# A change to a kernel

A Trainium2 kernel in Tile. Each change is traced through the code before it is run; then its result is given, and at the end why.

## The inputs

From the reference program:

~~~python
D_MODEL = 1024
BATCH = 1
SEQ = 256
DEPTH = 1
MEM_LEN = 256
CHUNK = 64
ML_HEADS = 4
ML_DV = D_MODEL // ML_HEADS
ML_DQK = ML_DV // 2
ML_QK_W = ML_HEADS * ML_DQK
ML_V_W = ML_HEADS * ML_DV
GDN_DK = 128
GDN_DV = 128
GDN_QK_HEADS = D_MODEL // GDN_DK
GDN_V_HEADS = 2 * GDN_QK_HEADS
GDN_QK_W = GDN_QK_HEADS * GDN_DK
GDN_V_W = GDN_V_HEADS * GDN_DV
GDN_CONV_CH = 2 * GDN_QK_W + GDN_V_W
CONV_K = 4
XA_HEADS = 4
XA_DH = D_MODEL // XA_HEADS
N_EXPERTS = 32
TOP_K = 4
D_EXPERT = D_MODEL
SWIGLU_LIMIT = 7.0
SWIGLU_ALPHA = 1.702
MOE_BLOCK = 256
DN_ALPHA = (2 * DEPTH) ** 0.25
DN_BETA = (8 * DEPTH) ** -0.25
LN_EPS = 1e-5
RMS_EPS = 1e-6
IN_SPLITS = (ML_QK_W, ML_QK_W, ML_V_W, ML_V_W, 2 * ML_HEADS,
             GDN_CONV_CH, GDN_V_W, GDN_V_HEADS, GDN_V_HEADS, D_MODEL, D_MODEL)
IN_W = sum(IN_SPLITS)
kernel_name = 'hybrid_mlstm_gdn_xattn_moe_deepnorm'
~~~

The reference program's inputs, by name, type and shape:

~~~text
x: float32 [1, 256, 1024]
mem: float32 [1, 256, 1024]
ln_in_g: float32 [1024]
ln_in_b: float32 [1024]
w_in: float32 [1, 1024, 11304]
ml_gate_bias: float32 [1, 8]
ml_norm_g: float32 [1, 1024]
gdn_conv_w: float32 [1, 4, 4096]
gdn_a_log: float32 [1, 16]
gdn_dt_bias: float32 [1, 16]
gdn_norm_g: float32 [1, 128]
w_branch_ml: float32 [1, 1024, 1024]
w_branch_gdn: float32 [1, 2048, 1024]
w_mix_out: float32 [1, 1024, 1024]
ln1_g: float32 [1, 1024]
ln1_b: float32 [1, 1024]
xa_wq: float32 [1, 1024, 1024]
xa_wk: float32 [1, 1024, 1024]
xa_wv: float32 [1, 1024, 1024]
xa_wo: float32 [1, 1024, 1024]
ln2_g: float32 [1, 1024]
ln2_b: float32 [1, 1024]
w_router: float32 [1, 1024, 32]
b_router: float32 [1, 32]
w_gu: float32 [1, 32, 1024, 2048]
b_gu: float32 [1, 32, 2048]
w_dn: float32 [1, 32, 1024, 1024]
b_dn: float32 [1, 32, 1024]
ln3_g: float32 [1, 1024]
ln3_b: float32 [1, 1024]
~~~

## The kernel

This version passes the check below. Parts that the changes do not touch are left out, as marked.

~~~python
from contextlib import ExitStack
import concourse.bass as bass
import concourse.tile as tile
from concourse import mybir
from concourse._compat import with_exitstack
F32 = mybir.dt.float32
F32R = mybir.dt.float32r
BF16 = mybir.dt.bfloat16
I32 = mybir.dt.int32
U32 = mybir.dt.uint32
AF = mybir.ActivationFunctionType
OP = mybir.AluOpType
AX = mybir.AxisListType
PSUM = bass.MemoryType.PSUM
DRAM = bass.MemoryType.DRAM
S = 256
D = 1024
KT = 8
CH = 64
NCH = S // CH
HQ = 8
HV = 16
MH = 4
NE = 32
CAP = 64
ALPHA = 2.0 ** 0.25
NEG = -1.0e30
RING = 20
ORD = "vmvvmvvmvvmvmmmm"
JY = 2
FILL = ["", "", "0", "gu", ""]
IY = 4
KD = (1, 1)
KQ = ((0, 1), (1, 1), (2, 1), (0, 0), (3, 1), (1, 0), (2, 0), (3, 0))
DS = 6
LN1Y = 2
GM_PRE = 3
R0 = 2
LY = 2
LY0 = 2
LY1 = 1
RY = [1, 0, 1, 2, 1, 1]
LK = 2
# ... lines 44 to 46 left out
    def __init__(self, w2d, r0, c0, x, tm=False, first=True, last=True, evac=None, before=None, after=None):
        self.w2d, self.r0, self.c0, self.x, self.tm = w2d, r0, c0, x, tm
        self.first, self.last, self.evac, self.before, self.after = first, last, evac, before, after
        self.ps, self.half_evac = None, None
@with_exitstack
def tile_layer(ctx: ExitStack, tc: tile.TileContext, A, out, stop=None):
# ... lines 53 to 57 left out
    const = ctx.enter_context(tc.tile_pool(name="const", bufs=1))
    keep = ctx.enter_context(tc.tile_pool(name="keep", bufs=1))
    dram = ctx.enter_context(tc.tile_pool(name="dram", bufs=1, space=DRAM))
    pctx = ctx.enter_context(ExitStack())
    psum = pctx.enter_context(tc.tile_pool(name="psum", bufs=1, space=PSUM))
    sm = ctx.enter_context(tc.tile_pool(name="small", bufs=2))
    rctx = ctx.enter_context(ExitStack())
    wpool = rctx.enter_context(tc.tile_pool(name="wpool", bufs=1, side="right"))
    act1 = rctx.enter_context(tc.tile_pool(name="act1", bufs=6, side="right"))
    tmp = rctx.enter_context(tc.tile_pool(name="tmp", bufs=9, side="right"))
    lctx = ctx.enter_context(ExitStack())
    act2 = lctx.enter_context(tc.tile_pool(name="act2", bufs=9))
    mk_pool = lctx.enter_context(tc.tile_pool(name="mix_small", bufs=1))
    def ps_proj(name):
        return psum.tile([128, 512], F32, name=name, tag="pp", bufs=3)
    def ps_misc(name):
        return psum.tile([128, 512], F32, name=name, tag="pt", bufs=5)
    def a1(shape, dt, name):
        return act1.tile(shape, dt, name=name, tag="a1")
    def a2(shape, dt, name):
        return act2.tile(shape, dt, name=name, tag="a2")
    def t2(shape, name, dt=F32):
        return tmp.tile(shape, dt, name=name, tag="t2")
    def bcast_row(dst, ap1d):
        nc.gpsimd.dma_start(dst, bass.AP(tensor=ap1d.tensor, offset=ap1d.offset, ap=[[0, 128], [1, D]]))
    def dump(t):
        nc.sync.dma_start(out[0].rearrange("(t p) d -> p t d", p=128), t)
    blocks = []
    sides = []
    def load(b, by_cols=False):
        b.raw = wpool.tile([128, KT, 256], F32, name="w_raw", tag="w_raw", bufs=2)
        b.hi, b.lo = [], []
        for c in range(2 if by_cols else 0):
            cs = slice(c * 128, (c + 1) * 128)
            nc.sync.dma_start(b.raw[:, :, cs],
                              b.w2d[b.r0:b.r0 + D, b.c0 + c * 128:b.c0 + (c + 1) * 128].rearrange("(k p) c -> p k c", p=128))
        for kh in range(0 if by_cols else 2):
            r0 = b.r0 + kh * 512
            nc.sync.dma_start(b.raw[:, 4 * kh:4 * kh + 4],
                              b.w2d[r0:r0 + 512, b.c0:b.c0 + 256].rearrange("(k p) c -> p k c", p=128))
    def split_part(b, c):
        if b.tm:
            shape, raw = [128, 4, 256], b.raw[:, 4 * c:4 * c + 4]
        else:
            shape, raw = [128, KT, 128], b.raw[:, :, c * 128:(c + 1) * 128]
        sp = wpool.tile([128, 2] + shape[1:], F32R, name="w_sp", tag="w_sp", bufs=4)
        hi, lo = sp[:, 0], sp[:, 1]
        nc.scalar.copy(hi, raw)
        nc.vector.tensor_sub(lo, raw, hi)
        b.hi.append(hi)
        b.lo.append(lo)
    def half(b, c, ks=None):
        xh, xl = b.x
        if b.ps is None:
            if b.last and not b.half_evac:
                b.ps = ps_proj("ps_proj").rearrange("p (c t) -> p c t", c=2)
            else:
# ... lines 115 to 117 left out
        for k in ks or range(KT):
            st, sp = b.first and k == 0, b.last and k == KT - 1
            if b.tm:
                wh, wl = b.hi[k // 4][:, k % 4], b.lo[k // 4][:, k % 4]
# ... lines 122 to 129 left out
    def step_sides():
        for g in list(sides):
            try:
                next(g)
            except StopIteration:
                sides.remove(g)
    def drain(g):
        if g in sides:
            for _ in g:
                pass
            sides.remove(g)
    def spawn(g):
        sides.append(g)
        try:
            next(g)
        except StopIteration:
            sides.remove(g)
        return g
    def run_blocks(seq, ahead=()):
        full = list(seq) + list(ahead)
        def get(i):
            return full[i] if i < len(full) else None
        prev = None
        for i, b in enumerate(seq):
            for c in range(2):
                if c == 0:
                    for j in (i, i + 1, i + 2):
                        nb = get(j)
                        if nb is not None and not hasattr(nb, "raw"):
                            load(nb)
                    while len(b.hi) < 2:
                        split_part(b, len(b.hi))
                nb = get(i + 1)
                while nb is not None and len(nb.hi) < (2 if nb.tm else c + 1):
                    split_part(nb, len(nb.hi))
                if c == 0 and b.before:
                    b.before()
                if not b.first and c == 0:
                    b.ps = full[i - 1].ps if i else prev_ps
                half(b, c)
                step_sides()
                if c == 0 and prev is not None and prev.last and prev.evac:
                    spawn(prev.evac(prev.ps))
                    prev = None
                if b.half_evac:
                    b.half_evac(b.ps[c], c)
            prev = b
        if prev is not None and prev.evac:
            spawn(prev.evac(prev.ps))
    def evac_now(gen):
        for _ in gen:
            pass
    ident = const.tile([128, 128], F32, name="ident")
    imj = const.tile([128, 128], F32, name="imj")
    nc.gpsimd.iota(imj, pattern=[[1, 128]], base=0, channel_multiplier=-1, allow_small_or_imprecise_dtypes=True)
    nc.vector.tensor_scalar(ident, imj, 0.0, None, op0=OP.is_equal)
    ones = const.tile([128, 128], F32, name="ones")
    nc.vector.memset(ones, 1.0)
    eps_ln = const.tile([128, 1], F32, name="eps_ln")
    nc.vector.memset(eps_ln, 1e-5)
    eps_rms = const.tile([128, 1], F32, name="eps_rms")
    nc.vector.memset(eps_rms, 1e-6)
    mt = a1([128, 2, D], F32, "mem_t")
    for c in range(2):
        for t in range(2):
            nc.sync.dma_start(mt[:, t, c * 512:(c + 1) * 512], mem2[t * 128:(t + 1) * 128, c * 512:(c + 1) * 512])
    hres = keep.tile([128, 2, D], F32, name="hres")
    def affine_col(dst, src, g, b, on_act):
        if on_act:
            nc.scalar.activation(dst, src, AF.Identity, bias=b, scale=g)
        else:
            nc.vector.tensor_scalar(dst, src, g, b, op0=OP.mult, op1=OP.add)
    def transpose_split(src, hi, lo, gb=None):
        for kp in range(KT // 2):
# ... lines 204 to 208 left out
            h = ps
            if gb is not None:
                h = t2([128, 2, S], "hT")
                for k in range(2):
# ... lines 213 to 217 left out
    def gen_affine(gb, g, b, n):
        bcast_row(gb[:, 0], g)
        bcast_row(gb[:, 1], b)
        for _ in range(n):
            yield
        for t in range(2):
            yield
            nc.vector.tensor_mul(hres[:, t], hres[:, t], gb[:, 0])
            yield
            nc.vector.tensor_add(hres[:, t], hres[:, t], gb[:, 1])
    def small_params():
        P = {}
# ... lines 230 to 232 left out
        rb = P["rb"] = mk_pool.tile([128, 2], F32, name="rb")
        nc.gpsimd.memset(rb, 0.0)
        def col(dst, ap, off, n, step):
            nc.gpsimd.dma_start(dst, bass.AP(tensor=ap.tensor, offset=ap.offset + off, ap=[[step, n], [1, 1]]))
# ... lines 237 to 241 left out
        P["smif"] = mk_pool.tile([128, KT, 8], F32, name="smif")
        P["sgab"] = mk_pool.tile([128, KT, 32], F32, name="sgab")
# ... lines 244 to 251 left out
    P = small_params()
# ... lines 253 to 256 left out
    mask128 = mk_pool.tile([128, 128], F32, name="mask128")
    nc.vector.tensor_scalar(mask128, imj, 0.0, NEG, op0=OP.is_lt, op1=OP.mult)
    mask_t = mk_pool.tile([128, CH], F32, name="mask_t")
    mask_n = mk_pool.tile([128, CH], F32, name="mask_n")
# ... lines 261 to 264 left out
    sel_m = mk_pool.tile([MH, MH, 128], F32, name="sel_m")
    nc.vector.tensor_copy(sel_m, ident[:MH, :MH][:, :, None].to_broadcast([MH, MH, 128]))
    sel_p = a2([16, HQ, 2, 64], F32, "sel_p")
    r16 = mk_pool.tile([16, 2, HQ], F32, name="r16")
    nc.vector.tensor_copy(r16, ident[:16, :16].rearrange("r (p h) -> r p h", p=2))
    nc.vector.tensor_copy(sel_p, r16.rearrange("r p h -> r h p")[:, :, :, None].to_broadcast([16, HQ, 2, 64]))
    rst = mk_pool.tile([96, 2, 3, HQ], F32, name="rst")
# ... lines 272 to 274 left out
    sgn = mk_pool.tile([128, 1], F32, name="sgn")
# ... lines 276 to 288 left out
    kT_d = dram.tile([128, KT * S], F32, name="kT_d")
    C = {}
    def gen_ln_in():
        st = sm.tile([128, 2, 2, 6], F32, name="ln_st0")
        mv = sm.tile([128, 2, 4], F32, name="ln_mv0")
        for _ in range(LY0):
            yield
        for t in range(2):
            for i in range(2):
                nc.vector.bn_stats(st[:, t, i], hres[:, t, i * 512:(i + 1) * 512])
            nc.vector.bn_aggr(mv[:, t, 0:2], st[:, t])
        nc.scalar.activation(mv[:, :, 2], mv[:, :, 1], AF.Sqrt, bias=eps_ln)
        nc.vector.reciprocal(mv[:, :, 3], mv[:, :, 2])
        for _ in range(LY1):
            yield
        for t in range(2):
            nc.vector.tensor_scalar(hres[:, t], hres[:, t], mv[:, t, 0:1], mv[:, t, 3:4], op0=OP.subtract, op1=OP.mult)
        pg = ps_misc("ps_gbin")
        nc.tensor.transpose(pg[:, :16], P["gb_r"], ident[:16, :16])
        gbc = mk_pool.tile([128, 16], F32, name="gbc_in")
        nc.vector.tensor_copy(gbc, pg[:, :16])
        for _ in range(LY):
            yield
        for i, _ in enumerate(transpose_split(hres, hT_hi, hT_lo, gbc)):
            if i % LK == LK - 1:
                yield
    def ev_xk(u):
        def f(ps):
            nc.scalar.copy(kT_sp[:, 2 * u:2 * u + 2], ps)
            if u == 3:
                nc.gpsimd.dma_start(kT_d, kT_sp.rearrange("p k t -> p (k t)"))
            return
            yield
        return f
    def gen_rows0():
        fac = C["fac"] = mk_pool.tile([128, 1], F32, name="fac")
# ... lines 325 to 331 left out
        cw = C["cw"] = mk_pool.tile([128, 4, 32], F32, name="cw")
        nc.vector.tensor_copy(cw, pv[:, 0:128].rearrange("p (j t) -> p j t", j=4))
        ng = C["ng"] = mk_pool.tile([128, 9], F32, name="ng")
# ... lines 335 to 337 left out
    def gen_rows():
# ... lines 339 to 344 left out
        stack = C["stack"] = mk_pool.tile([96, S], F32, name="stack")
        nc.vector.memset(stack, 0.0)
        L = slice(64, 112)
        R = a2([128, 8, S], F32, "row_tmp")
        rows, sp_u, sp_w, sp_l, cum, dmul = (R[:, i] for i in range(6))
        li = R[0:MH, 6]
        bcum = R[0:MH, 7]
        nc.vector.tensor_scalar(rows[L], ps[L, :S], rb[L, 0:1], sgn[L], op0=OP.add, op1=OP.mult)
        nc.vector.tensor_scalar(li, ps[0:4, :S], rb[0:4, 0:1], None, op0=OP.add)
        nc.scalar.activation(sp_w[L], rows[L], AF.Abs)
        nc.scalar.activation(sp_u[L], sp_w[L], AF.Exp, scale=-1.0)
        nc.vector.memset(dmul, 1.0)
        for c in range(NCH):
            nc.vector.memset(dmul[96:128, c * CH:c * CH + 1], 0.0)
        nc.vector.tensor_scalar(sp_w[L], sp_u[L], 1.0, None, op0=OP.add)
        for _ in range(RY[0]):
            yield
        nc.scalar.activation(sp_l[L], sp_w[L], AF.Ln)
        nc.vector.scalar_tensor_tensor(sp_u[L], sp_w[L], 1.0, sp_u[L], op0=OP.subtract, op1=OP.subtract)
        nc.vector.reciprocal(sp_w[L], sp_w[L])
        for _ in range(RY[1]):
# ... lines 366 to 372 left out
        for _ in range(RY[2]):
# ... lines 374 to 378 left out
        for _ in range(RY[3]):
# ... lines 380 to 386 left out
        gcol = C["gcol"] = mk_pool.tile([128, NCH, 3, HQ], F32, name="gcol")
        nc.vector.tensor_copy(gcol, pg)
        edec = C["edec"] = mk_pool.tile([128, NCH, HQ], F32, name="edec")
        nc.vector.tensor_sub(edec, gcol[:, :, 2], gcol[:, :, 0])
        nc.scalar.activation(edec, edec, AF.Exp)
        egam = C["egam"] = mk_pool.tile([128, NCH, HQ], F32, name="egam")
        nc.scalar.activation(egam, gcol[:, :, 0], AF.Exp)
        for _ in range(RY[4]):
# ... lines 395 to 398 left out
        mc = C["mc"] = mk_pool.tile([MH, S], F32, name="mc")
# ... lines 400 to 402 left out
        for _ in range(RY[5]):
# ... lines 404 to 413 left out
        egt = C["egt"] = mk_pool.tile([128, NCH, HV], F32, name="egt")
        nc.scalar.activation(egt, pe1, AF.Exp)
        mflo = C["mflo"] = mk_pool.tile([128, 2, MH], F32, name="mflo")
        nc.scalar.activation(mflo, pc[:, :, 1], AF.Exp, scale=-1.0)
        mcol = C["mcol"] = mk_pool.tile([128, 2, MH], F32, name="mcol")
# ... lines 419 to 443 left out
    ss = mk_pool.tile([128, NCH, 16], F32, name="ss")
    sel16 = mk_pool.tile([128, 31], F32, name="sel16")
    nc.gpsimd.memset(sel16, 0.0)
    nc.gpsimd.memset(sel16[:, 15:16], 1.0)
    b2 = mk_pool.tile([128, NCH, HQ], F32, name="b2")
    begam = mk_pool.tile([128, NCH, HQ], F32, name="begam")
    rbeta = mk_pool.tile([128, NCH, HQ], F32, name="rbeta")
    def conv_taps(ps, ch0):
        cw = C["cw"]
        y = t2([128, 2, S], "cv_y")
        for c in range(2):
            nc.scalar.activation(y[:, c], ps[:, c], AF.Copy, scale=cw[:, 3, ch0 + c:ch0 + c + 1])
        for j in range(1, 4):
            for c in range(2):
                nc.vector.scalar_tensor_tensor(y[:, c, j:], ps[:, c, :S - j], cw[:, 3 - j, ch0 + c:ch0 + c + 1],
                                               y[:, c, j:], op0=OP.mult, op1=OP.add)
        return y
# ... lines 461 to 508 left out
    def gen_kk():
        e_t, e_n, gcol = C["e_t"], C["e_n"], C["gcol"]
        yield
        t = sm.tile([128, NCH, HQ], F32, name="b2_t")
# ... lines 513 to 530 left out
    def gen_inv():
        a_n = C["e_n"]
        an2 = a_n.rearrange("p h c j -> p (h c) j")
        a_d = dram.tile([4, 32, 32, 32], F32, name="a_d")
# ... lines 535 to 544 left out
        for _ in range(4):
# ... lines 546 to 557 left out
        xt_d = dram.tile([4, 32, 32, 32], F32, name="xt_d")
        x_d = dram.tile([2, 32, 32, 32], F32, name="x_d")
# ... lines 560 to 570 left out
        for _ in range(IY):
# ... lines 572 to 610 left out
    oss = mk_pool.tile([128, NCH, HQ], F32, name="oss")
    def gen_scan():
# ... lines 613 to 616 left out
        for c in range(NCH):
            V = {}
            def key_state(g):
                gs = slice(4 * g, 4 * g + 4)
                p = ps_misc("ps_ks").rearrange("p (h d) -> p h d", h=4)
                for k in range(4):
                    for par in range(2):
                        nc.tensor.matmul(p[par * 64:par * 64 + 64, k], kq[g][:, k, c, 0], st[:, 4 * g + k, par],
                                         start=True, stop=True)
                t1 = t2([128, 4, 128], "sc_t")
                nc.vector.tensor_mul(t1, p, begam[:, c, gs][:, :, None].to_broadcast([128, 4, 128]))
                nc.vector.tensor_sub(vP[g][:, :, c], vP[g][:, :, c], t1)
# ... lines 629 to 688 left out
        t = sm.tile([128, NCH, HQ], F32, name="os_t")
# ... lines 690 to 704 left out
    M = {}
    def ev_mqk(u):
        def f(ps):
            if "qk" not in M:
                M["qk"] = a1([128, 2, MH, S], F32, "mqk")
            nc.scalar.activation(M["qk"][:, u // 2, 2 * (u % 2):2 * (u % 2) + 2], ps, AF.Copy,
                                 scale=1.0 if u < 2 else 128.0 ** -0.5)
            return
            yield
        return f
    def ev_mv(u):
        def f(ps):
            if "v" not in M:
                M["v"] = a1([128, 2, MH, 256], F32, "mvt")
            nc.scalar.copy(M["v"][:, :, u], ps)
            return
            yield
        return f
    def gen_mlstm():
        mqk, mvt, mc, mcol, mflo = M["qk"], M["v"], C["mc"], C["mcol"], C["mflo"]
        hm = M["h"] = a1([128, 2, D], F32, "hm")
        v4 = mk_pool.tile([128, 3, MH, 2], F32, name="ml_v")
        E = {}
# ... lines 728 to 774 left out
    def ev_gm(u):
        def f(ps):
            if "gm" not in M:
                M["gm"] = a1([128, KT, S], F32, "gm")
            nc.scalar.activation(M["gm"][:, 2 * u:2 * u + 2], ps, AF.Sigmoid)
            return
            yield
        return f
# ... lines 783 to 804 left out
    def ev_yml(u):
        def f(ps):
            m = M["gm"][:, 2 * u:2 * u + 2]
            nc.vector.tensor_mul(m, m, ps)
            return
            yield
        return f
    og = []
    def ev_gz(u):
        def f(ps):
            drain(C["scan"])
            if len(og) <= u // 4:
                og.append((a2([128, KT, S], F32R, f"og_hi{u // 4}"), a2([128, KT, S], F32R, f"og_lo{u // 4}")))
            sg = t2([128, 2, S], "gate_s")
            nc.scalar.activation(sg, ps, AF.Silu)
            hi, lo = og[u // 4]
            ks = slice(2 * (u % 4), 2 * (u % 4) + 2)
            nc.vector.tensor_mul(sg, sg, C["oT"][u // 4][:, ks])
            yield
            nc.scalar.copy(hi[:, ks], sg)
            nc.vector.tensor_sub(lo[:, ks], sg, hi[:, ks])
        return f
    mT = []
    def ev_gg(u):
        def f(ps):
            if "gg" not in M:
                M["gg"] = a1([128, 4, 2, S], F32, "gg")
            nc.scalar.activation(M["gg"][:, u], ps, AF.Sigmoid)
            return
            yield
        return f
    def ev_yg(u):
        def f(ps):
            if not mT:
                mT.extend([a1([128, KT, S], F32R, "mT_hi"), a1([128, KT, S], F32R, "mT_lo")])
            sg = M["gg"][:, u]
            ks = slice(2 * u, 2 * u + 2)
            for c in range(2):
                nc.vector.tensor_mul(sg[:, c], sg[:, c], ps[c])
            nc.vector.tensor_add(sg, sg, M["gm"][:, ks])
            nc.scalar.copy(mT[0][:, ks], sg)
            nc.vector.tensor_sub(mT[1][:, ks], sg, mT[0][:, ks])
            return
            yield
        return f
    LN = {}
    def ev_res(which, u):
        def f(ps, t=slice(0, 2)):
            if which not in LN:
                LN[which] = (sm.tile([128, 2, 4, 6], F32, name=f"ln_st{which}"), sm.tile([128, 2, 4], F32, name=f"ln_mv{which}"))
            cs = slice(u * 256, (u + 1) * 256)
            nc.vector.scalar_tensor_tensor(hres[:, t, cs], hres[:, t, cs], ALPHA, ps, op0=OP.mult, op1=OP.add)
            for i in (range(2) if isinstance(t, slice) else [t]):
                nc.vector.bn_stats(LN[which][0][:, i, u], hres[:, i, cs])
            return
            yield
        return f
    def ev_norm(which):
        def f(ps, t):
            for _ in ev_res(which, 3)(ps, t):
                pass
            st, mv = LN[which]
            nc.vector.bn_aggr(mv[:, t, 0:2], st[:, t])
            nc.scalar.activation(mv[:, t, 2:3], mv[:, t, 1:2], AF.Sqrt, bias=eps_ln)
            nc.vector.reciprocal(mv[:, t, 3:4], mv[:, t, 2:3])
            nc.vector.tensor_scalar(hres[:, t], hres[:, t], mv[:, t, 0:1], mv[:, t, 3:4], op0=OP.subtract, op1=OP.mult)
        return f
# ... lines 872 to 897 left out
    for i, _ in enumerate(transpose_split(mt, memT_hi, memT_lo)):
# ... lines 899 to 906 left out
    def start_kk():
        def g():
            yield from gen_kk()
            yield from gen_inv()
            while C.get("v_done", 0) < HQ:
                yield
            yield from gen_scan()
        C["scan"] = spawn(g())
    conv[10].before = start_kk
    def start_decay():
        spawn(gen_decay())
# ... lines 918 to 943 left out
    XA = {}
    def gen_mem2():
        mt2 = a1([128, 2, D], F32, "mem_t2")
        nc.gpsimd.dma_start(mt2, mem2.rearrange("(t p) d -> p t d", p=128))
        XA["m_hi"] = a1([128, KT, S], F32R, "memT2_hi")
        XA["m_lo"] = a1([128, KT, S], F32R, "memT2_lo")
        for _ in range(3):
            yield
        yield from transpose_split(mt2, XA["m_hi"], XA["m_lo"])
# ... lines 953 to 963 left out
    late = ctx.enter_context(tc.tile_pool(name="late", bufs=1, reuse_waits="tile"))
    ring1 = ctx.enter_context(tc.tile_pool(name="ring1", bufs=6, reuse_waits="tile"))
    xctx = ctx.enter_context(ExitStack())
    xa2 = xctx.enter_context(tc.tile_pool(name="xa2", bufs=3, reuse_waits="tile"))
    def ax(shape, dt, name):
        return xa2.tile(shape, dt, name=name, tag="ax")
    W = {"n": 0, "pool2": None, "t": {}}
    def load_expert_tile():
        n = W["n"]
        if n >= NE * 12:
            return
        W["n"] += 1
        e, i = divmod(n, 12)
        r = n if n < RING - 1 else (list(range(8)) + [RING - 1] + list(range(8, RING - 1)))[(n - RING + 1) % RING]
        if r < 6:
            w = ring1.tile([128, 2 * D], F32, name="ew1", tag="ew1")
        elif r < 12:
            w = a1([128, 2 * D], F32, "ew2")
        elif r < 14:
            w = wpool.tile([128, 2 * D], F32, name="ew3", tag="w_raw", bufs=2)
        elif r < 18:
            w = wpool.tile([128, 2 * D], F32, name="ew4", tag="w_sp", bufs=4)
        else:
            w = W["pool2"].tile([128, 2 * D], F32, name="ew5", tag="ew5")
        if i < 8:
            nc.sync.dma_start(w, A["w_gu"][0, e, i * 128:(i + 1) * 128, :])
        else:
            k = i - 8
            for q in range(2) if n == NE * 12 - 1 else [slice(0, 2)]:
                nc.sync.dma_start(w.rearrange("p (k c) -> p k c", k=2)[:, q],
                                  A["w_dn"][0, e, k * 256:(k + 1) * 256, :].rearrange("(k p) c -> p k c", p=128)[:, q])
        W["t"][e, i] = w
    gbr = late.tile([32, 128], F32, name="gbr")
    for i, nm in enumerate(("ln1_g", "ln1_b", "ln2_g", "ln2_b")):
        nc.gpsimd.dma_start(gbr[8 * i:8 * i + 8], A[nm].rearrange("o (k p) -> (o k) p", p=128))
    gbc = late.tile([128, 32], F32, name="gbc")
    wr = late.tile([128, KT, NE], F32, name="wr")
    nc.gpsimd.dma_start(wr, A["w_router"][0].rearrange("(k p) e -> p k e", p=128))
    br = late.tile([1, NE], F32, name="br")
    nc.gpsimd.dma_start(br, A["b_router"])
    bgu = late.tile([128, 512], F32, name="bgu")
    for g in range(4):
        nc.gpsimd.dma_start(bgu[g * 32:(g + 1) * 32], A["b_gu"][0, :, g * 512:(g + 1) * 512])
    bdn = late.tile([128, 512], F32, name="bdn")
# ... lines 1008 to 1010 left out
    io32 = late.tile([128, NE], F32, name="io32")
    nc.gpsimd.iota(io32, pattern=[[1, NE]], base=0, channel_multiplier=0, allow_small_or_imprecise_dtypes=True)
    io64 = late.tile([128, CAP], F32, name="io64")
    nc.gpsimd.iota(io64, pattern=[[1, CAP]], base=1, channel_multiplier=0, allow_small_or_imprecise_dtypes=True)
    tri = late.tile([128, 128], BF16, name="tri")
    nc.vector.tensor_scalar(tri, imj, 0.0, None, op0=OP.is_gt)
    ones_b = late.tile([128, 128], BF16, name="ones_b")
    nc.vector.memset(ones_b, 1.0)
    def affine2(dst, src, k, on_act):
        affine_col(dst, src, gbc[:, 16 + k:17 + k], gbc[:, 24 + k:25 + k], on_act)
    def gen_ln1():
        pg2 = ps_misc("ps_g2")
        nc.tensor.transpose(pg2[:, :32], gbr, ident[:32, :32])
        nc.vector.tensor_copy(gbc, pg2[:, :32])
        hi = XA["h_hi"] = a1([128, KT, S], F32R, "h1T_hi")
        lo = XA["h_lo"] = a1([128, KT, S], F32R, "h1T_lo")
        for _ in range(LN1Y):
            yield
        yield from transpose_split(hres, hi, lo, gbc)
        kT = XA["kT"] = a1([128, KT, S], F32, "kT")
        nc.gpsimd.dma_start(kT.rearrange("p k t -> p (k t)"), kT_d)
        yield from gen_affine(ax([128, 2, D], F32, "ln1_gb"), A["ln1_g"], A["ln1_b"], 6)
    RT = {}
    def gen_router():
        wrg = RT["w"] = late.tile([128, KT, NE], F32, name="wrg")
# ... lines 1036 to 1040 left out
        rb = RT["b"] = late.tile([1, NE], F32, name="rbias")
# ... lines 1042 to 1048 left out
    def ev_xv(u):
        def f(ps):
            if "v" not in XA:
                XA["v"] = a1([128, 2, D], F32, "xv")
            nc.scalar.copy(XA["v"][:, :, u * 256:(u + 1) * 256], ps)
            return
            yield
        return f
    def attention(hd, q):
        kT = XA["kT"]
        if "o" not in XA:
            XA["o"] = (ax([128, KT, S], F32R, "xoT_hi"), ax([128, KT, S], F32R, "xoT_lo"))
        pss = ps_misc("ps_xs").rearrange("p (t m) -> p t m", t=2)
        pb = t2([128, 2, S], "x_p")
        v4 = sm.tile([128, 2, 4], F32, name="x_v")
# ... lines 1064 to 1068 left out
        for t in range(2):
            nc.scalar.activation(pb[:, t], pss[:, t], AF.Exp, bias=v4[:, t, 0:1], accum_out=v4[:, t, 1:2])
        nc.vector.reciprocal(v4[:, :, 2], v4[:, :, 1])
        for t in range(2):
            nc.vector.tensor_scalar(pb[:, t], pb[:, t], v4[:, t, 2:3], None, op0=OP.mult)
# ... lines 1074 to 1089 left out
    def ev_xq(u):
        def f(ps):
            q = t2([128, 2, S], "x_q")
            nc.scalar.activation(q, ps, AF.Copy, scale=1.0 / 16.0)
            yield
            yield from attention(u, q)
        return f
# ... lines 1097 to 1099 left out
    def fetch(to):
        def f():
            if W["n"] < to:
                load_expert_tile()
        return f
    def fetch_all(to):
        def f():
            while W["n"] < to:
                load_expert_tile()
        return f
    for b in xv_b + xq_b:
        b.before = fetch(6)
# ... lines 1112 to 1114 left out
    run_blocks(xv_b[:3], att[:2])
    while "kT" not in XA:
        next(g_ln1)
    for b in xq_b:
# ... lines 1119 to 1122 left out
    for b in wo_b[:2]:
        b.ps = [(ps_proj if b is wo_b[0] else ps_misc)("ps_proj%d" % c)[:, :256] for c in range(2)]
    load(wo_b[2])
    fetch_all(10)()
# ... lines 1127 to 1160 left out
    moe = ctx.enter_context(tc.tile_pool(name="moe", bufs=1, reuse_waits="tile"))
    W["pool2"] = ctx.enter_context(tc.tile_pool(name="ring4", bufs=2, reuse_waits="tile"))
    zT = W["pool2"].tile([128, KT, S], F32, name="zT", tag="ew5")
    fetch_all(RING - 1)()
    def m2(shape, name, dt=F32):
        return tmp.tile(shape, dt, name=name, tag="t2")
    z = hres
    def to_zT(t, ps2):
        for kq in range(2):
            ps = ps2[kq].rearrange("p (k t) -> p k t", k=4)
            for k in range(4):
                kk = 4 * kq + k
                nc.tensor.transpose(ps[:, k], z[:, t, kk * 128:(kk + 1) * 128], ident)
            (nc.vector.tensor_copy if t and kq else nc.scalar.copy)(zT[:, 4 * kq:4 * kq + 4, t * 128:(t + 1) * 128], ps)
    def logits(t, ps):
        nc.tensor.matmul(ps[:, :NE], ones[0:1, :], RT["b"], start=True, stop=False)
        for k in range(KT):
            nc.tensor.matmul(ps[:, :NE], zT[:, k, t * 128:(t + 1) * 128], RT["w"][:, k], start=False, stop=k == KT - 1)
        return ps[:, :NE]
# ... lines 1180 to 1182 left out
    psum = ctx.enter_context(tc.tile_pool(name="psum2", bufs=1, space=PSUM, reuse_waits="tile"))
    pacc = [[psum.tile([128, 512], F32, name=f"pacc{t}{n}") for n in range(2)] for t in range(2)]
    def ps_x(name):
        return psum.tile([128, 512], F32, name=name, tag="px", bufs=2)
    def ps_gu(name):
        return psum.tile([128, 512], F32, name=name, tag="pgu", bufs=2)
    top = moe.tile([128, 2, 8], F32, name="top")
    tix = moe.tile([128, 2, 8], U32, name="tix")
    oh4 = moe.tile([128, 2, 4, NE], F32, name="oh4")
    rtb = moe.tile([128, 2, NE], BF16, name="rtb")
    def residual(t, n):
        for k in range(4):
            nc.tensor.matmul(pacc[t][n][:, k * 128:(k + 1) * 128], zT[:, 4 * n + k, t * 128:(t + 1) * 128],
                             RT["dg"][n][:, k], start=k == 0, stop=False, skip_group_check=True)
    def gu_bias(e, i):
        w = ps_gu("ps_u" if i else "ps_g")
        for n in range(2):
            g = 2 * i + n
            nc.tensor.matmul(w[n * 64:n * 64 + 64],
                             ident[g * 32:(g + 1) * 32, g * 32 + e:g * 32 + e + 1].to_broadcast([NE, CAP]),
                             bgu[g * 32:(g + 1) * 32], start=True, stop=False,
                             tile_position=(g * 32, n * 64))
        return w
    gu0 = []
    def fill(i):
        for c in FILL[i]:
            if c in "gu":
                gu0.append(gu_bias(0, "gu".index(c)))
            else:
                residual(*divmod(int(c), 2))
# ... lines 1213 to 1217 left out
    for t in range(2):
        nc.vector.max(top[:, t], lg[t])
        nc.vector.max_index(tix[:, t], top[:, t], lg[t])
        nc.vector.tensor_tensor(oh4[:, t], io32[:, None, :].to_broadcast([128, 4, NE]),
                                tix[:, t, 0:4][:, :, None].to_broadcast([128, 4, NE]), op=OP.is_equal)
        with nc.allow_low_precision("counts of 0 and 1"):
            nc.vector.tensor_reduce(rtb[:, t], oh4[:, t].rearrange("p k e -> p e k"), axis=AX.X, op=OP.add)
    fill(2)
    pp = ps_x("ps_pos")[:, :3 * NE].rearrange("p (t e) -> p t e", t=3)
# ... lines 1227 to 1231 left out
    pos = moe.tile([128, 2, NE], F32, name="pos")
    nc.vector.scalar_tensor_tensor(pos, pp[:, 0:2], 1.0, rtb, op0=OP.add, op1=OP.mult)
    EB = 2
    XG = {}
    def gather(b, part=slice(0, EB)):
        if b not in XG:
            XG[b] = (moe.tile([128, 2, EB, CAP], F32, name="oh"), moe.tile([128, KT, EB, CAP], F32, name="xg"))
# ... lines 1239 to 1253 left out
    cnt = moe.tile([128, NE], F32, name="cnt")
# ... lines 1255 to 1258 left out
    w4 = moe.tile([128, 2, 4], F32, name="w4")
    wsum = moe.tile([128, 2, 2], F32, name="wsum")
    nc.vector.tensor_tensor(w4, top[:, :, 0:4], top[:, :, 0:1].to_broadcast([128, 2, 4]), op=OP.subtract)
    nc.scalar.activation(w4, w4, AF.Exp)
    nc.vector.tensor_reduce(wsum[:, :, 0], w4, axis=AX.X, op=OP.add)
    nc.vector.reciprocal(wsum[:, :, 1], wsum[:, :, 0])
    nc.vector.tensor_mul(w4, w4, wsum[:, :, 1:2].to_broadcast([128, 2, 4]))
    for t in range(2):
        nc.vector.tensor_mul(oh4[:, t], oh4[:, t], w4[:, t][:, :, None].to_broadcast([128, 4, NE]))
    gate = moe.tile([128, 2, NE], F32, name="gate")
    nc.vector.tensor_reduce(gate, oh4.rearrange("p t k e -> p t e k"), axis=AX.X, op=OP.add)
    ov = moe.tile([128, NE], F32, name="ov")
    nc.vector.tensor_scalar(ov, cnt, float(CAP), None, op0=OP.is_gt)
    zr32 = moe.tile([128, NE], F32, name="zr32")
    nc.vector.memset(zr32, 0.0)
    rank = moe.tile([128, NE], F32, name="rank")
    nc.vector.tensor_tensor_scan(rank, zr32, ov, 0.0, op0=OP.add, op1=OP.add)
    nov = moe.tile([1, 1], I32, name="nov")
    nc.vector.tensor_copy(nov, rank[0:1, NE - 1:NE])
    gov = moe.tile([128, 2, NE], F32, name="gov")
    nc.vector.scalar_tensor_tensor(gov, pos, float(CAP), gate, op0=OP.is_gt, op1=OP.mult)
    def gates_transposed():
        pgt = ps_x("ps_gT")
        gT = m2([128, S], "gT")
        g2 = m2([128, 2, 2, 64], "g2")
        nc.vector.memset(g2, ALPHA)
        nc.vector.tensor_copy(g2[:, :, :, 0:NE], gate[:, :, None, :].to_broadcast([128, 2, 2, NE]))
        for t in range(2):
            nc.tensor.transpose(pgt[:, t * 128:(t + 1) * 128], g2[:, t].rearrange("p a e -> p (a e)"), ident)
        nc.vector.tensor_copy(gT, pgt[:, :S])
        return gT
    def swiglu(pg, pu):
        g = m2([128, 512], "sw_g")
        nc.vector.tensor_scalar(g, pg, 7.0, None, op0=OP.min)
        sg = m2([128, 512], "sw_s")
        nc.scalar.activation(sg, g, AF.Sigmoid, scale=1.702)
        u = m2([128, 512], "sw_u")
        nc.vector.tensor_scalar(u, pu, 7.0, -7.0, op0=OP.min, op1=OP.max)
        nc.vector.scalar_tensor_tensor(g, u, 1.0, g, op0=OP.add, op1=OP.mult)
        nc.vector.tensor_mul(g, g, sg)
        return g
    def combine(e, ct, y):
        for t in range(2):
            for n in range(2):
                q = slice(n * 64, n * 64 + 64)
                nc.tensor.matmul(pacc[t][n], ct[q, t * 128:(t + 1) * 128], y[q], start=False, stop=e == NE - 1,
                                 skip_group_check=True)
    st3 = moe.tile([128, 2, 2, 6], F32, name="ln_st3")
    mv3 = moe.tile([128, 2, 2], F32, name="ln_mv3")
    sd3 = moe.tile([128, 4], F32, name="ln_sd3")
    def ln3_stats():
        for t in range(2):
            for n in range(2):
                nc.vector.bn_stats(st3[:, t, n], pacc[t][n])
            nc.vector.bn_aggr(mv3[:, t], st3[:, t])
        nc.scalar.activation(sd3[:, 0:2], mv3[:, :, 1], AF.Sqrt, bias=eps_ln)
        nc.vector.reciprocal(sd3[:, 0:2], sd3[:, 0:2])
        nc.vector.scalar_tensor_tensor(sd3[:, 2:4], mv3[:, :, 0], -1.0, sd3[:, 0:2], op0=OP.mult, op1=OP.mult)
    def overflow(ovt, brow, ovw):
        hT, aT = ovt[:, 0], ovt[:, 1]
        cur = moe.tile([128, 1], F32, name="cur")
        nc.vector.memset(cur, 1.0)
        sel = moe.tile([128, NE], F32, name="ov_sel")
        gc = moe.tile([128, 4], F32, name="ov_gc")
        scr = moe.tile([128, NE], F32, name="ov_scr")
        eid = moe.tile([1, 1], I32, name="ov_eid")
        n_ov = nc.values_load(nov[0:1, 0:1], min_val=0, max_val=NE)
        with tc.For_i(0, n_ov, 1):
            nc.vector.scalar_tensor_tensor(sel, rank, cur, ov, op0=OP.is_equal, op1=OP.mult)
            nc.vector.tensor_scalar(cur, cur, 1.0, None, op0=OP.add)
            for t in range(2):
                nc.vector.scalar_tensor_tensor(scr, gov[:, t], 1.0, sel, op0=OP.mult, op1=OP.mult,
                                               accum_out=gc[:, t:t + 1])
            nc.vector.scalar_tensor_tensor(scr, io32, 1.0, sel, op0=OP.mult, op1=OP.mult, accum_out=gc[:, 2:3])
            nc.vector.tensor_copy(eid, gc[0:1, 2:3])
            ev = nc.sync.value_load(eid[0:1, 0:1], min_val=0, max_val=NE - 1)
            nc.sync.dma_start(brow, A["b_gu"][0, bass.ds(ev, 1)])
            nw = 0
            for t in range(2):
                for k in range(0, KT, 4):
                    ps = ps_x("ov_hT")
                    for i in range(4):
                        nc.tensor.transpose(ps[:, i * 128:(i + 1) * 128], z[:, t, (k + i) * 128:(k + i + 1) * 128], ident)
                    for i in range(4):
                        affine2(hT[:, k + i], ps[:, i * 128:(i + 1) * 128], k + i, bool(i % 2))
                for j in range(2):
                    pgu = [ps_gu("ov_g"), ps_gu("ov_u")]
                    for i in range(2):
                        c0 = i * D + j * 512
                        nc.tensor.matmul(pgu[i], ones[0:1, :], brow[:, c0:c0 + 512], start=True, stop=False)
                    for k in range(KT):
                        w = ovw[nw % 2].rearrange("p (i c) -> p i c", i=2)[:, :, :512]
                        nw += 1
                        src = A["w_gu"][0, bass.ds(ev, 1), k * 128:(k + 1) * 128, :]
                        src = src.rearrange("o p (i c) -> p (o i) c", i=2)[:, :, j * 512:(j + 1) * 512]
                        nc.sync.dma_start(w, src)
                        for i in range(2):
                            nc.tensor.matmul(pgu[i], hT[:, k], w[:, i], start=False, stop=k == KT - 1)
                    a = swiglu(pgu[0], pgu[1])
                    pa = ps_x("ov_pa")
                    for b in range(4):
                        nc.tensor.transpose(pa[:, b * 128:(b + 1) * 128], a[:, b * 128:(b + 1) * 128], ident)
                    nc.scalar.copy(aT[:, 4 * j:4 * j + 4].rearrange("p b s -> p (b s)"), pa)
                py = [ps_gu("ov_y0"), ps_gu("ov_y1")]
                for k in range(KT):
                    w = ovw[nw % 2][:, :D]
                    nw += 1
                    nc.sync.dma_start(w, A["w_dn"][0, bass.ds(ev, 1), k * 128:(k + 1) * 128, :].rearrange("o p c -> (o p) c"))
                    for n in range(2):
                        nc.tensor.matmul(py[n], aT[:, k], w[:, n * 512:(n + 1) * 512], start=k == 0, stop=k == KT - 1)
                for n in range(2):
                    ysb = m2([128, 512], "ov_ys")
                    nc.scalar.activation(ysb, py[n], AF.Copy, scale=gc[:, t:t + 1])
                    nc.vector.tensor_add(pacc[t][n], pacc[t][n], ysb)
            ln3_stats()
    pend = None
    def expert(e):
        nonlocal pend
        oh, xg = XG[e // EB]
        ei = e % EB
        wt = W["t"]
        og = m2([128, 2, 2, CAP], "ohg")
        for t in range(2):
            nc.vector.tensor_scalar(og[:, t], oh[:, t, ei:ei + 1].to_broadcast([128, 2, CAP]),
                                    gate[:, t, e:e + 1], None, op0=OP.mult)
        pg, pu = [gu_bias(e, i) for i in range(2)] if e else gu0
        for k in range(KT):
            for w, c0 in ((pg, 0), (pu, D)):
                for n in range(2):
                    nc.tensor.matmul(w[n * 64:n * 64 + 64], xg[:, k, ei], wt[e, k][:, c0 + n * 512:c0 + (n + 1) * 512],
                                     start=False, stop=k == KT - 1)
            if e == 0 and k == 4:
                gT = gates_transposed()
            if e == NE - 1 and k == 2:
                combine(*pend)
                pend = None
        a = swiglu(pg, pu)
        if pend:
            combine(*pend)
        elif e == 0:
            for t in range(2):
                for n in range(2):
                    if str(2 * t + n) not in "".join(FILL):
                        residual(t, n)
                    q = slice(n * 64, n * 64 + 33)
                    nc.tensor.matmul(pacc[t][n], gT[q, t * 128:(t + 1) * 128], bdn[q], start=False, stop=False,
                                     skip_group_check=True)
        if e == 0:
            gather(0, slice(1, EB))
        elif ei == EB - 1 and e + 1 < NE:
            gather(e // EB + 1)
        pa = ps_x("ps_aT")
        for b in range(4):
            nc.tensor.transpose(pa[:, b * 128:(b + 1) * 128], a[:, b * 128:(b + 1) * 128], ident)
        aT = m2([128, 4, 2, CAP], "aT")
        nc.scalar.copy(aT.rearrange("p b n s -> p (b n s)"), pa)
        pc = ps_x("ps_ct")
        for t in range(2):
            nc.tensor.transpose(pc[:, t * 128:(t + 1) * 128], og[:, t].rearrange("p a s -> p (a s)"), ident)
        ct = m2([128, S], "ct")
        nc.vector.tensor_copy(ct, pc[:, :S])
        py = ps_x("ps_y")
        for k in range(KT):
            wd = wt[e, 8 + k // 2].rearrange("p (k c) -> p k c", k=2)[:, k % 2]
            for n in range(2):
                nc.tensor.matmul(py[n * 64:n * 64 + 64], aT[:, k % 4, k // 4], wd[:, n * 512:(n + 1) * 512],
                                 start=k == 0, stop=k == KT - 1)
        y = m2([128, 512], "y")
        nc.scalar.copy(y, py)
        pend = (e, ct, y)
    for e in range(NE):
        while W["n"] < min(NE * 12, 12 * (e + 1) + RING - (e == 0)):
            load_expert_tile()
        if e == NE - 1:
            gb3 = ring1.tile([128, 2, D], F32, name="ln3_gb", tag="ew1")
            for i, nm in enumerate(("ln3_g", "ln3_b")):
                row = A[nm]
                nc.sync.dma_start(gb3[:, i], bass.AP(tensor=row.tensor, offset=row.offset, ap=[[0, 128], [1, D]]))
            yo = a1([128, 2, D], F32, "yo")
            ovt = a1([128, 2, KT, 128], F32, "ov_t")
            brow = a1([128, 2 * D], F32, "ov_b")[0:1]
            ovw = [a1([128, 2 * D], F32, "ov_w") for _ in range(2)]
        expert(e)
    combine(*pend)
    ln3_stats()
    overflow(ovt, brow, ovw)
    for t in range(2):
        for n in range(2):
            ns = slice(n * 512, (n + 1) * 512)
            nc.scalar.activation(yo[:, t, ns], pacc[t][n], AF.Identity, bias=sd3[:, 2 + t:3 + t], scale=sd3[:, t:t + 1])
            nc.vector.tensor_mul(yo[:, t, ns], yo[:, t, ns], gb3[:, 0, ns])
            (nc.gpsimd if t != n else nc.vector).tensor_add(yo[:, t, ns], yo[:, t, ns], gb3[:, 1, ns])
            nc.sync.dma_start(out[0, t * 128:(t + 1) * 128, ns], yo[:, t, ns])
_INS = ['x', 'mem', 'ln_in_g', 'ln_in_b', 'w_in', 'ml_gate_bias', 'ml_norm_g', 'gdn_conv_w', 'gdn_a_log',
        'gdn_dt_bias', 'gdn_norm_g', 'w_branch_ml', 'w_branch_gdn', 'w_mix_out', 'ln1_g', 'ln1_b',
        'xa_wq', 'xa_wk', 'xa_wv', 'xa_wo', 'ln2_g', 'ln2_b', 'w_router', 'b_router', 'w_gu', 'b_gu',
        'w_dn', 'b_dn', 'ln3_g', 'ln3_b']
def kernel(**inputs):
# ... lines 1457 to 1463 left out
    for name in _INS:
        a = _np.ascontiguousarray(inputs[name])
        arrays[f"in_{name}_dram"] = a
        aps[name] = nc.dram_tensor(f"in_{name}_dram", a.shape, _mybir.dt.from_np(a.dtype), kind="ExternalInput").ap()
    out = nc.dram_tensor("out_0_dram", (1, S, D), _mybir.dt.from_np(_np.dtype("float32")), kind="ExternalOutput").ap()
# ... lines 1469 to 1473 left out
~~~

## The check

Each version is built for the chip and then run in the instruction-level simulator with its race detector on. The run must end, and the outputs must be finite and agree with the reference within bounds. A version can fail by a data race, a semaphore race, a deadlock, NaN or inf, wrong values, a read of memory that it has not written, or a refusal by the build. The simulator fills memory that was never written with NaN and refuses most reads of bytes that still belong to an earlier tile. Tile gives a tile its slot at its first write; tiles of one tag take their slots in the order in which the code first writes them, while other ready work may be reordered; a deadlock over slots is found when the kernel is built. The race detector takes semaphore waits and drains, with what follows from them, as order. Queue order serves between TensorE's matmuls and transposes, except in the row-tile case below; on another engine it does not order a compute instruction's write after an earlier compute instruction's read, whatever the distance. It also counts as data races, when nothing orders them, two engines on one PSUM bank and 32-partition quadrant, reads included; two matmuls from different row tiles of one tiling mode into one bank and quadrant; and two Pool instructions in which different Q7 cores both read or both write the same 16 partitions, the cores being counted from each operand's start partition. A wait on an engine's compute instruction covers its earlier compute instructions. Most reads of SBUF or PSUM bytes last written under another tensor's name are refused, padding included.

## Change 1, to the kernel above

~~~diff
--- before.py
+++ after.py
@@ -28,6 +28,8 @@
 RING = 20
 ORD = "vmvvmvvmvvmvmmmm"
 JY = 2
+CK = 2
+CT = (0,)
 FILL = ["", "", "0", "gu", ""]
 IY = 4
 KD = (1, 1)
@@ -1297,32 +1299,21 @@
         nc.vector.scalar_tensor_tensor(g, u, 1.0, g, op0=OP.add, op1=OP.mult)
         nc.vector.tensor_mul(g, g, sg)
         return g
-    def combine(e, ct, y):
-        for t in range(2):
+    def combine(e, ct, y, ts=range(2)):
+        for t in ts:
             for n in range(2):
                 q = slice(n * 64, n * 64 + 64)
                 nc.tensor.matmul(pacc[t][n], ct[q, t * 128:(t + 1) * 128], y[q], start=False, stop=e == NE - 1,
                                  skip_group_check=True)
     st3 = moe.tile([128, 2, 2, 6], F32, name="ln_st3")
     mv3 = moe.tile([128, 2, 2], F32, name="ln_mv3")
-    sd3 = moe.tile([128, 4], F32, name="ln_sd3")
-    def ln3_stats():
-        for t in range(2):
-            for n in range(2):
-                nc.vector.bn_stats(st3[:, t, n], pacc[t][n])
-            nc.vector.bn_aggr(mv3[:, t], st3[:, t])
-        nc.scalar.activation(sd3[:, 0:2], mv3[:, :, 1], AF.Sqrt, bias=eps_ln)
-        nc.vector.reciprocal(sd3[:, 0:2], sd3[:, 0:2])
-        nc.vector.scalar_tensor_tensor(sd3[:, 2:4], mv3[:, :, 0], -1.0, sd3[:, 0:2], op0=OP.mult, op1=OP.mult)
-    def overflow(ovt, brow, ovw):
+    sd3 = moe.tile([128, 2], F32, name="ln_sd3")
+    def overflow(n_ov, cur, ovt, brow, ovw):
         hT, aT = ovt[:, 0], ovt[:, 1]
-        cur = moe.tile([128, 1], F32, name="cur")
-        nc.vector.memset(cur, 1.0)
         sel = moe.tile([128, NE], F32, name="ov_sel")
         gc = moe.tile([128, 4], F32, name="ov_gc")
         scr = moe.tile([128, NE], F32, name="ov_scr")
         eid = moe.tile([1, 1], I32, name="ov_eid")
-        n_ov = nc.values_load(nov[0:1, 0:1], min_val=0, max_val=NE)
         with tc.For_i(0, n_ov, 1):
             nc.vector.scalar_tensor_tensor(sel, rank, cur, ov, op0=OP.is_equal, op1=OP.mult)
             nc.vector.tensor_scalar(cur, cur, 1.0, None, op0=OP.add)
@@ -1370,7 +1361,6 @@
                     ysb = m2([128, 512], "ov_ys")
                     nc.scalar.activation(ysb, py[n], AF.Copy, scale=gc[:, t:t + 1])
                     nc.vector.tensor_add(pacc[t][n], pacc[t][n], ysb)
-            ln3_stats()
     pend = None
     def expert(e):
         nonlocal pend
@@ -1389,12 +1379,11 @@
                                      start=False, stop=k == KT - 1)
             if e == 0 and k == 4:
                 gT = gates_transposed()
-            if e == NE - 1 and k == 2:
-                combine(*pend)
-                pend = None
+            if e == NE - 1 and k == CK:
+                combine(*pend, CT)
         a = swiglu(pg, pu)
         if pend:
-            combine(*pend)
+            combine(*pend, range(2) if e < NE - 1 else [t for t in range(2) if t not in CT])
         elif e == 0:
             for t in range(2):
                 for n in range(2):
@@ -1434,21 +1423,38 @@
             for i, nm in enumerate(("ln3_g", "ln3_b")):
                 row = A[nm]
                 nc.sync.dma_start(gb3[:, i], bass.AP(tensor=row.tensor, offset=row.offset, ap=[[0, 128], [1, D]]))
+            cur = moe.tile([128, 1], F32, name="cur")
+            nc.vector.memset(cur, 1.0)
             yo = a1([128, 2, D], F32, "yo")
             ovt = a1([128, 2, KT, 128], F32, "ov_t")
             brow = a1([128, 2 * D], F32, "ov_b")[0:1]
             ovw = [a1([128, 2 * D], F32, "ov_w") for _ in range(2)]
+            overflow(n_ov, cur, ovt, brow, ovw)
         expert(e)
+        if e == 0:
+            n_ov = nc.values_load(nov[0:1, 0:1], min_val=0, max_val=NE)
     combine(*pend)
-    ln3_stats()
-    overflow(ovt, brow, ovw)
+    for t in range(2):
+        for n in range(2):
+            nc.vector.bn_stats(st3[:, t, n], pacc[t][n])
+        nc.vector.bn_aggr(mv3[:, t], st3[:, t])
+        nc.scalar.activation(sd3[:, t:t + 1], mv3[:, t, 1:2], AF.Sqrt, bias=eps_ln)
+        nc.vector.reciprocal(sd3[:, t:t + 1], sd3[:, t:t + 1])
+    nb3 = moe.tile([128, 1], F32, name="ln_nb3")
+    nc.vector.scalar_tensor_tensor(nb3, mv3[:, 1, 0:1], -1.0, sd3[:, 1:2], op0=OP.mult, op1=OP.mult)
     for t in range(2):
         for n in range(2):
             ns = slice(n * 512, (n + 1) * 512)
-            nc.scalar.activation(yo[:, t, ns], pacc[t][n], AF.Identity, bias=sd3[:, 2 + t:3 + t], scale=sd3[:, t:t + 1])
-            nc.vector.tensor_mul(yo[:, t, ns], yo[:, t, ns], gb3[:, 0, ns])
-            (nc.gpsimd if t != n else nc.vector).tensor_add(yo[:, t, ns], yo[:, t, ns], gb3[:, 1, ns])
-            nc.sync.dma_start(out[0, t * 128:(t + 1) * 128, ns], yo[:, t, ns])
+            v = yo[:, t, ns]
+            if t and n == 0:
+                nc.scalar.activation(v, pacc[t][n], AF.Identity, bias=nb3, scale=sd3[:, t:t + 1])
+                nc.gpsimd.tensor_mul(v, v, gb3[:, 0, ns])
+                nc.gpsimd.tensor_add(v, v, gb3[:, 1, ns])
+            else:
+                nc.vector.scalar_tensor_tensor(v, pacc[t][n], mv3[:, t, 0:1], gb3[:, 0, ns],
+                                               op0=OP.subtract, op1=OP.mult)
+                nc.vector.scalar_tensor_tensor(v, v, sd3[:, t:t + 1], gb3[:, 1, ns], op0=OP.mult, op1=OP.add)
+            nc.sync.dma_start(out[0, t * 128:(t + 1) * 128, ns], v)
 _INS = ['x', 'mem', 'ln_in_g', 'ln_in_b', 'w_in', 'ml_gate_bias', 'ml_norm_g', 'gdn_conv_w', 'gdn_a_log',
         'gdn_dt_bias', 'gdn_norm_g', 'w_branch_ml', 'w_branch_gdn', 'w_mix_out', 'ln1_g', 'ln1_b',
         'xa_wq', 'xa_wk', 'xa_wv', 'xa_wo', 'ln2_g', 'ln2_b', 'w_router', 'b_router', 'w_gu', 'b_gu',
~~~

### Trace

1. Hunks in order.
- `CK = 2`, `CT = (0,)`: constants.
- `combine` takes `ts`; `sd3` shrinks to [128, 2]; `ln3_stats` goes; `cur` and `n_ov` become arguments of `overflow`.
- The `ln3_stats()` call in the `For_i` body goes.
- Expert 31: `combine(*pend, CT)` at k = 2, the other t after `swiglu`; `pend` is no longer cleared. Touches `pacc` and tag `t2`.
- `cur` and `overflow(...)` move before `expert(31)`; `values_load` moves after `expert(0)`. Touches tags `px`, `pgu` (2 bufs each), `t2` (9), `a1` (6).
- New tail: statistics per t, `nb3`, Vector and GpSimd output paths on `pacc`, `yo`, `gb3`.

2. Is each combine issued once? At e = 1 and e = 15, `e < NE - 1` gives `range(2)`, as before. At e = 31, k = 2, `pend` is (30, ct, y): t = 0, both n, `stop` false. After `swiglu`, `[t for t in range(2) if t not in CT]` = [1]. Then `pend = (e, ct, y)` sets 31, and the final `combine(*pend)` covers both t with `stop` true. Every expert reaches all four banks once.

3. Does the longer life of (ct30, y30) exhaust tag `t2`? Allocation per expert: ohg, sw_g, sw_s, sw_u, aT, ct, y, 7 tiles on 9 slots. Up to the deferred combine in expert 31 the live set is ct30, y30, ohg31, sw_g, sw_s, sw_u: 6. Experts 1 to 30 hold the same set, since their combine also follows `swiglu`. Six fits in nine.

4. Is `n_ov` bound and `nov` written? `nc.vector.tensor_copy(nov, rank[0:1, NE - 1:NE])` stands before the expert loop. The load follows `expert(0)`, and its use comes at e = 31 in the same Python scope. The value now occupies a register over 30 experts of static code; the Trainium skill does not say what a long-lived register costs. One value is a small demand. `cur` is set to 1.0 by its memset just before the call.

5. Which tiles now cross the loop? Before the change nothing of the expert stream was pending at `For_i`. Now these are live:
- `t2`: ct30 and y30, read after the loop. The body allocates sw_g, sw_s, sw_u twice per t and ov_ys twice: 16 allocations per trip, at most 3 or 4 needed together, against 7 free slots.
- `px`: ps_aT30, ps_ct30, ps_y30 all have their last readers (`nc.scalar.copy(y, py)` among them) inside `expert(30)`. Both slots can be released before the loop.
- `pgu`: `swiglu` of expert 30 has read both; `gu_bias(31, i)` comes after the loop.

No ring in PSUM is held across.

6. Does tag `a1` have room? At e = 30 the bound is min(384, 12·31 + 20) = 384, so all tiles of expert 31 (n = 372 to 383) are loaded. The index is (n − 19) % 20 into [0..7, 19, 8..18].
- n = 372: 353 % 20 = 13, r = 12; n = 373 to 378 give r = 13 to 18.
- n = 379: index 0, r = 0; n = 380 to 383 give r = 1 to 4.

So expert 31 sits in `w_raw`, `w_sp`, `ew5` and `ew1`, none in `a1`. The last `a1` weights have indices 6, 7, 9, 10, 11, 12, that is n = 365, 366, 368 to 371, all of expert 30 (n = 360 to 371), read only by its matmuls. After `expert(30)` six slots can free. `ovt`, `brow` and two `ovw` need 4; `yo` is first written in the tail. Had expert 31 held three or more of the six `a1` slots, the loop would have waited on later code; the arithmetic excludes it.

7. Does `gb3` block? `ew1` has 6 slots; n = 379 to 383 hold 5. The sixth held n = 364 (index 5, r = 5), `wt[30, 4]`, released by expert 30's gate-up matmuls. Its DMA lines are unmoved and depend on nothing after the loop.

8. Are the loop's inputs still intact? It reads `rank`, `ov`, `gov`, `io32`, `z`, `gbc`, `ones`, `ident`, all written before the expert loop in pools with their own tags. `gather` is partly left out. The last call is `gather(15)` at e = 29, before the loop.

9. Does the VectorE add survive inside an open accumulation group? `nc.vector.tensor_add(pacc[t][n], pacc[t][n], ysb)` now lands after combine 29 and before combines 30 and 31. The Trainium skill, "PSUM — Partial Sum Buffer", states that VectorE writes neither set nor clear the written-bits, and that a matmul without `first_mm` adds to engine-written data where the bit is set. `residual` uses `start=k == 0`, clearing the bank once and then writing four column blocks over 128 partitions, which sets all 512 columns. Later matmuls on `pacc` carry `start=False`. Each `pacc` tile is a full bank, so starts in `px` and `pgu` banks do not reach it. Combine 30 therefore adds onto the overflow sum. The add has one tensor in PSUM named as output and input, fp32, and is ordered against the matmuls by Tile's tracking of the tile. The same page allows a synchronised read in mid-group.

10. What leaves with `ln3_stats`? The old body recomputed statistics after each overflow add. Now all adds precede the single statistics pass, which follows the last combine, for n_ov = 0 as for n_ov > 0. The removed Vector reads of `pacc` ordered nothing that Tile does not derive afresh.

11. Row tiles in `combine`: n = 0 uses partitions 0 to 63 and n = 1 uses 64 to 127, into different banks `pacc[t][0]` and `pacc[t][1]`. A bank always receives the same row tile, whatever `ts` is.

12. Tail values. `mv3[:, t]` holds mean and variance; `sd3[:, t:t + 1]` becomes 1/sqrt(var + eps) for t = 0, 1, within width 2.
- (0,0), (0,1), (1,1): v = (pacc − mean)·g, then v·rstd + b, equal to the normalised form.
- (1,0): `nb3` = −mean₁·rstd₁; the activation gives pacc·rstd₁ + nb3, then ·g, + b.

All four slices of `out` are stored.

13. Tail legality and banks. The first `scalar_tensor_tensor` has one PSUM tensor, a [128, 1] fp32 pointer scalar and an SBUF tensor, all from partition 0. GpSimd touches only `yo` and `gb3` in SBUF. Its two instructions span partitions 0 to 127 on every operand, so each core keeps its own 16, and Tile records the read-after-write on `v`. ScalarE reads `pacc[1][0]`; its bias `nb3` derives from `bn_aggr` on t = 1, which follows VectorE's `bn_stats` read of that bank. VectorE's later reads go to the other three banks, so no two engines meet on one.

14. Weighing. No step reaches a failure. The riskiest new access is the VectorE write into `pacc` before combines 30 and 31; `start=False` in `combine` on bits already set closes it. Next is slot pressure at the earlier loop, closed by the ring arithmetic of step 6. What remains possible is a builder refusal or slot deadlock around the loop, which the printed lines do not indicate. The forecast is a pass.

Verdict before the run: it passes the check (chance of passing: 77 in 100).

### Result

The version deadlocked.

~~~text
DeadlockException: Deadlock detected!
Tile sw_g_10648 (needed by I-10574, BassTileLoopBlock from kernel.py::1317) is waiting for a slot of tag 't2' of pool 'tmp' (bufs=9); only 2 of that tag's slots are held (by ct_10539, y_10558), but this control-flow block can't start until as many are free as its body uses.
If the tiles on a line above must be live at the same time, raise bufs= for their tag or give some of them another tag.
  line 1475, in kernel: with _tile.TileContext(nc) as tc:
~~~

## Trying a fix

The message says that the loop block of `overflow` cannot start: its body needs more `t2` slots free than the 7 left beside `ct_10539` and `y_10558`. Per t the body calls `swiglu` twice, three tiles each, and writes two `ov_ys`: 16 tiles per trip against 9 slots, so all 9 are likely asked for. The held pair is expert 30's, kept in `pend`; its combines stand in `expert(31)`, after the loop. Moving `overflow(n_ov, cur, ovt, brow, ovw)` before `expert(e)` set this off. Step 5 counted simultaneous need instead. A repair has to keep that one pair out of `t2`. Combining before the loop would undo the split. Tag `a1` has six slots: `ovt`, `brow`, two `ovw` and `yo` take five, and one tile can hold both operands.

~~~diff
--- before.py
+++ after.py
@@ -1405,5 +1405,7 @@
         for t in range(2):
             nc.tensor.transpose(pc[:, t * 128:(t + 1) * 128], og[:, t].rearrange("p a s -> p (a s)"), ident)
-        ct = m2([128, S], "ct")
+        if e == NE - 2:
+            cy = a1([128, 3 * S], F32, "cy")
+        ct = cy[:, :S] if e == NE - 2 else m2([128, S], "ct")
         nc.vector.tensor_copy(ct, pc[:, :S])
         py = ps_x("ps_y")
@@ -1413,5 +1415,5 @@
                 nc.tensor.matmul(py[n * 64:n * 64 + 64], aT[:, k % 4, k // 4], wd[:, n * 512:(n + 1) * 512],
                                  start=k == 0, stop=k == KT - 1)
-        y = m2([128, 512], "y")
+        y = cy[:, S:] if e == NE - 2 else m2([128, 512], "y")
         nc.scalar.copy(y, py)
         pend = (e, ct, y)
~~~

No `t2` tile then crosses the loop, so nine slots can free. `cy` takes 768 of the 2048 fp32 elements of an `a1` slot, so no memory is added. It can take the slot of n = 365, whose last reader is a gate-up matmul of expert 30. The loop's four `a1` tiles leave one slot for `yo`, six in all. Risks are the register held from `expert(0)` and an unseen fault in the mid-group add or the new tail. Chance of passing: 82 in 100.

The patched version passed the check.

The run confirms that the build gets past the slot wait and that the check passes; the patched version was not run on a chip. It does not print the loop's exact `t2` demand, so nine stays an inference. The try was too strict in saying that a repair has to keep the pair out of `t2`: the message also names more `bufs=` for the tag, which was not tried. The patch cures the fault for the check and keeps the early `overflow` and the split combine. It gives up the spare sixth `a1` slot. The two edits were tested only together.

## Why change 1 failed

The deciding rule comes from the message: a control-flow block cannot start until as many slots of a tag are free as its body uses. Before the change the final `combine(*pend)` preceded `overflow`, so every `t2` tile could be released before the loop. Now the loop needs more than the seven slots left, and the last readers of the two tiles that hold the others stand behind it.

On a chip. The build stops while the instructions are being ordered, so no program exists and nothing reaches a chip.

The trace in hindsight. Step 5 found the right tiles, "`t2`: ct30 and y30, read after the loop", and counted 16 allocations correctly. It then dismissed them with "at most 3 or 4 needed together, against 7 free slots". This assumed without checking that a `For_i` body draws and returns slots one at a time, as static code does.

The printed code gave a warning: the earlier kernel entered the loop with no `t2` tile pending, so its pass offered no evidence for a partly held ring. The question should have stayed open as the leading risk.

Step 14 is false in saying that the printed lines do not indicate a slot deadlock around the loop. It is also false that the arithmetic of step 6 closes the slot pressure there: step 6 counts tag `a1` alone. The ring arithmetic of steps 6 and 7 recounts correctly, and the sixth `a1` slot that it leaves is the one that the patched version uses.

To carry over. When a control-flow block such as `For_i` is moved, or a tile's last reader is moved behind one, list for each tag that its body allocates from the tiles written before the block and read after it. Compare the remaining slots with the body's allocations of that tag, counted up to the tag's `bufs`, not with its peak live count. The cap is inferred: the earlier kernel passed with the same 16 allocations on 9 slots, all of which could be free.
